# A change to a kernel

A Trainium2 kernel in Tile. Each change is traced through the code before it is run; then its result is given, and at the end why.

## The inputs

From the reference program:

~~~python
D_MODEL = 1024
BATCH = 1
SEQ = 512
DEPTH = 1
SSD_EXPAND = 2
SSD_D_INNER = SSD_EXPAND * D_MODEL
SSD_HEAD_DIM = 64
SSD_N_HEADS = SSD_D_INNER // SSD_HEAD_DIM
SSD_N_GROUPS = 4
SSD_D_STATE = 128
SSD_CONV = 4
SSD_CHUNK = 128
SSD_CONV_DIM = SSD_D_INNER + 2 * SSD_N_GROUPS * SSD_D_STATE
ATT_HEAD_DIM = 64
ATT_N_HEADS = D_MODEL // ATT_HEAD_DIM
ATT_N_KV = 4
ATT_WINDOW = 128
ATT_BLOCK = 128
ATT_SCALE = ATT_HEAD_DIM ** -0.5
ROPE_THETA = 500000.0
ROPE_DIM = ATT_HEAD_DIM // 4
MOE_N_GROUPS = 8
MOE_EXPERTS_PER_GROUP = 8
MOE_N_EXPERTS = MOE_N_GROUPS * MOE_EXPERTS_PER_GROUP
MOE_TOP_K = 2
MOE_D_FF = 256
MOE_BLOCK = 128
RMS_EPS = 1e-6
COL_Z = SSD_D_INNER
COL_XBC = SSD_CONV_DIM
COL_DT = SSD_N_HEADS
COL_Q = ATT_N_HEADS * ATT_HEAD_DIM
COL_K = ATT_N_KV * ATT_HEAD_DIM
COL_V = ATT_N_KV * ATT_HEAD_DIM
COL_GATE = D_MODEL
IN_COLS = COL_Z + COL_XBC + COL_DT + COL_Q + COL_K + COL_V + 2 * COL_GATE
DEPTH_2 = 2
N_META = 16
BLOCK_Q = 128
SB_HEADS = 16
EPS = 1e-6
def setup_inputs(seed=0):
    out = dict(first_inputs(seed))
    for name, value in second_inputs(seed + 1).items():
        if name != "x":
            out[name + "_2"] = value
    return out
def setup_inputs(seed=0):
    import zlib
    import numpy as np
    out = dict(_drawn_inputs(seed))
    spreads = {}
    factors = {'ssd_norm_g': 2.845,
     'q_norm_g': 8.0,
     'k_norm_g': 7.701,
     'sinks': 64.0,
     'b_router_group': 4.063,
     'b_router_expert': 4.328,
     'kv_norm_g_2': 2.823,
     'kv_k_norm_g_2': 6.59,
     'b_norm_g_2': 5.737,
     'b_q_norm_g_2': 5.703,
     'b_subln_g_2': 3.027}
    for name, (base, spread) in spreads.items():
        noise = np.random.default_rng([zlib.crc32(name.encode()), seed]).standard_normal(out[name].shape)
        drawn = base * np.exp(spread * noise) if base else spread * noise
        out[name] = __import__('jax').numpy.asarray(drawn.astype(out[name].dtype))
    for name, factor in factors.items():
        out[name] = (out[name] * factor).astype(out[name].dtype)
    return out
~~~

## The kernel

This version passes the check below. Parts that the changes do not touch are left out, as marked.

~~~python
# ... lines 1 to 5 stand in the diff
from concourse import mybir
F32 = mybir.dt.float32
F32R = mybir.dt.float32r
BF16 = mybir.dt.bfloat16
I32 = mybir.dt.int32
AF = mybir.ActivationFunctionType
ALU = mybir.AluOpType
AX = mybir.AxisListType
ET = mybir.EngineType
PSUM = bass.MemoryType.PSUM
DRAM = bass.MemoryType.DRAM
D = 1024
T1 = 512
T2 = 528
# ... lines 20 to 49 left out
class K:
    def __init__(self, ctx, tc, I, O):
        self.ctx, self.tc, self.nc, self.I, self.O = ctx, tc, tc.nc, I, O
        self.evac_n = 0
        self.mw, self.morder = {}, [(0, 0), (0, 1), (0, 2), (1, 0), (1, 1), (2, 0), (2, 1), (3, 0), (3, 1), (1, 2), (2, 2)] + [
            x for e in range(4, 64) for x in ((e, 0), (e, 1), (e - 1, 2))] + [(63, 2)]
        self.setup()
    def setup(self):
        tc, ctx, nc = self.tc, self.ctx, self.nc
        self.cp = ctx.enter_context(tc.tile_pool(name="cst", bufs=1))
        self.st = ctx.enter_context(tc.tile_pool(name="st", bufs=1))
        self.gp = ctx.enter_context(tc.tile_pool(name="gp", bufs=1))
        self.ps = ctx.enter_context(tc.tile_pool(name="ps", bufs=1, space=PSUM))
        self.dr = ctx.enter_context(tc.tile_pool(name="dr", bufs=1, space=DRAM))
# ... lines 64 to 71 left out
        self.xs = ExitStack()
        self.xp = self.xs.enter_context(tc.tile_pool(name="xp", bufs=1, side="right"))
# ... lines 74 to 77 left out
    NRAW, NSPL = 3, 2
    mn = 0
    def S(self, dt=F32, name="s"):
        return self.act.tile([128, self.slot], dt, tag="s", bufs=self.NS, name=name)
    def P(self, tag="m", bufs=6, name="pm"):
        return self.ps.tile([128, 512], F32, tag=tag, bufs=bufs, name=name)
    def pin(self, ins):
        return self.tc.keep_in_program_order(ins)
    @property
    def PV(self):
        k = self
        class Pinned:
            def __getattr__(self, name):
                f = getattr(k.nc.vector, name)
                return lambda *a, **kw: k.pin(f(*a, **kw))
# ... lines 93 to 99 left out
    def load(self, src, w):
        nc = self.nc
        raw = self.st.tile([128, 2112], F32, tag="raw", bufs=self.NRAW, name="raw")
        nc.sync.dma_start(raw[:, :w], src)
        return raw
    def load_split(self, src, w, K=8, raw=None, g=None):
        nc = self.nc
        raw = self.load(src, w) if raw is None else raw
        if g is not None:
            for x in (slice(0, K // 2), slice(K // 2, K)):
                r3 = raw[:, :w].rearrange("p (k c) -> p k c", k=K)[:, x]
                nc.gpsimd.tensor_tensor(r3, r3, g[:, x].unsqueeze(2).to_broadcast([128, K // 2, w // K]), op=ALU.mult)
        h = self.st.tile([128, 2112], F32R, tag="wh", bufs=self.NSPL, name="wh")
        l = self.st.tile([128, 2112], F32R, tag="wl", bufs=self.NSPL, name="wl")
        for x in (slice(0, w // 2), slice(w // 2, w)):
# ... lines 115 to 120 stand in the diff
        self.split_to(h[:, :w], l[:, :w], src, scale)
        return h, l
    def split_to(self, h, l, src, scale=None):
        nc = self.nc
        if scale is None:
            nc.scalar.activation(h, src, AF.Copy)
            nc.vector.tensor_tensor(l, src, h.bitcast(F32), op=ALU.subtract)
        else:
            nc.scalar.activation(h, src, AF.Copy, scale=scale)
            nc.vector.scalar_tensor_tensor(l, src, scale, h.bitcast(F32), op0=ALU.mult, op1=ALU.subtract)
    def mm3(self, out, ah, al, bh, bl, K=8, start=True, stop=True):
        for _ in self.mm3s(out, ah, al, bh, bl, K, K, start, stop):
            pass
    def mm3s(self, out, ah, al, bh, bl, K, step, start=True, stop=True):
        n = 3 * K
        i = 0
        for k in range(K):
# ... lines 138 to 150 stand in the diff
            self.nc.vector.tensor_copy(out, in_)
        else:
            self.nc.scalar.activation(out, in_, AF.Copy)
    def rsqrt(self, out, ss, scale, n, name="rs", rows=128):
        nc = self.nc
        v = self.sm.tile([128, 80], F32, tag="rsv", bufs=2, name=name + "v")[0:rows, :n]
        y = self.sm.tile([128, 80], F32, tag="rsy", bufs=2, name=name + "y")[0:rows, :n]
        t = self.sm.tile([128, 80], F32, tag="rst", bufs=2, name=name + "t")[0:rows, :n]
        nc.vector.tensor_scalar(v, ss, scale, EPS, op0=ALU.mult, op1=ALU.add)
        nc.scalar.activation(y, v, AF.Ln)
        nc.scalar.activation(y, y, AF.Exp, scale=-0.5)
# ... lines 162 to 164 left out
    def bc_row(self, src, w, name):
        t = self.cp.tile([128, w], F32, name=name)
        self.nc.gpsimd.dma_start(t, bass.AP(tensor=src.tensor, offset=src.offset, ap=[[0, 128], [1, w]]))
        return t
    def small(self, src, shape, name, dt=F32):
        t = self.cp.tile(shape, dt, name=name)
        self.nc.sync.dma_start(t, src)
        return t
    def weave(self, main, fills, per_step):
        due = 0.0
        for w in main:
            due = min(due, 4.0) + (per_step if per_step is not None else w)
            while due > 0 and fills:
                c = next(fills[0], None)
                if c is None:
                    fills.pop(0)
                else:
                    due -= c
    def rest(self, fills):
        for f in fills:
            for _ in f:
                pass
# ... lines 187 to 190 left out
    def block1_body(self):
        nc, tc, I = self.nc, self.tc, self.I
# ... lines 193 to 195 left out
        for t in range(4):
            xt.append([self.S(name="xa")[:, :512] for _ in range(2)])
# ... lines 198 to 200 left out
        raw0 = [self.load(I["w_xbc"][0], 2048)]
# ... lines 202 to 218 left out
        for k in range(8):
            hh.append(self.X("hh"))
            hl.append(self.X("hl"))
            self.split_to(hh[k], hl[k], ph[k], g1[:, k:k + 1])
# ... lines 223 to 233 left out
        for name, shape in (("xbc_d", [24, 128, 512]), ("bk_d", [4, 128, 512]), ("z_d", [16, 128, 512]),
                            ("gate_d", [2, 512, 1024]), ("oT_d", [8, 128, 512])):
            setattr(self, name, self.dr.tile(shape, F32, name=name))
        self.wide = 2
        self.rest([self.dense_x(conv, 0, 4, raw0)])
        cs = self.sincos(posi)
        dq = [[self.S(name="dq") for _ in range(3)] for _ in range(4)]
        dtr = sm.tile([128, 4, 32], F32, name="dtr")
        for u in range(6):
            w = 264 if u < 4 else 256
            src = I["w_dq264"][u] if u < 4 else I["w_dq256"][u - 4]
            wh, wl = self.load_split(src, 8 * w)
            for t in range(4):
                p = self.PD()
                ts = slice(t * 128, (t + 1) * 128)
                self.mm3(p[:, :w], lambda k: hh[k][:, ts], lambda k: hl[k][:, ts], lambda k: wh[:, k], lambda k: wl[:, k])
                self.evac(dq[t][u // 2][:, (u % 2) * 256:(u % 2 + 1) * 256], p[:, :256])
# ... lines 251 to 255 left out
        fills = [self.dense_x(conv, 4, 12), self.dense_z(0, 4)]
        self.weave(self.swa(dq, qkg, snk, cs), fills, None)
        self.rest(fills)
        acc = [[None] * 2 for _ in range(4)]
        ya = [[None] * 2 for _ in range(4)]
        del hh, hl
        fills = [self.dense_z(4, 8), self.dense_g()]
        self.wide = 1
        self.weave(self.ssd(dskT, sgT, acc, ya, fills), fills, None)
        self.wide = 2
        self.rest(fills)
        x2 = [[self.S(name="x2") for _ in range(2)] for _ in range(4)]
        th = [[self.S(name="th")[:, :512] for _ in range(2)] for _ in range(4)]
# ... lines 269 to 274 left out
        N = self.norm2_prep()
# ... lines 276 to 285 left out
        step = 0
        for _ in self.ssd_out(3, self.last_norm, acc):
# ... lines 288 to 296 left out
        for n in range(4):
            wh, wl = self.load_split(I["w_out"][n], 2048)
# ... lines 299 to 322 left out
    def norm2_prep(self):
        nc, sm, I = self.nc, self.sm, self.I
        self.x2_d = self.dr.tile([512, 1024], F32, name="x2_d")
        nc.gpsimd.tensor_copy(self.ltb, self.c[:, C_LT:C_LT + 128])
        N = dict(g2=[self.S(name="g2")[:, :512] for _ in range(2)], h2={})
        for i in range(2):
            src = I["norm2_g"]
# ... lines 330 to 372 left out
        hT = []
# ... lines 374 to 406 left out
    def router(self):
        nc, pool, rt, CAP = self.nc, self.mt, self.rt, self.CAP
        lg = self.lg
        V = nc.vector
        T = lambda shape, name, dt=F32: rt.tile(shape, dt, name=name)
        K = lambda shape, name, dt=F32: pool.tile(shape, dt, name=name)
# ... lines 413 to 421 left out
        V.tensor_reduce(el, el4, axis=AX.X, op=ALU.add)
        v1, oh1, f1 = self.first_max(el, 8, "a")
        el2 = T([128, 4, 8], "el2")
        V.scalar_tensor_tensor(el2, oh1, NEG, el, op0=ALU.mult, op1=ALU.add)
        v2, oh2, f2 = self.first_max(el2, 8, "b")
        oh = T([128, 4, 8], "oh12")
        V.tensor_tensor(oh, oh1, oh2, op=ALU.add)
# ... lines 429 to 462 left out
        V.tensor_scalar(slot, rank, float(CAP), 8192.0, op0=ALU.is_ge, op1=ALU.mult)
        V.tensor_tensor(eid, eid, rank, op=ALU.add)
        V.tensor_tensor(slot, slot, eid, op=ALU.add)
# ... lines 466 to 469 left out
        V = self.PV
# ... lines 471 to 474 left out
        V.tensor_tensor(sta, cum, cnt, op=ALU.subtract)
# ... lines 476 to 482 left out
        V.tensor_reduce(pg, e, axis=AX.X, op=ALU.add)
        V.reciprocal(pg, pg)
        V.tensor_scalar(s, e2, 1.0, None, op0=ALU.add)
        V.reciprocal(s, s)
        gw = self.gw = [K([128, 4], "gw0"), K([128, 4], "gw1")]
        V.tensor_tensor(gw[0], s, pg, op=ALU.mult)
        V.tensor_tensor(gw[1], gw[0], e2, op=ALU.mult)
        ab = []
        for k in range(2):
            for t in range(4):
                A, B = [rt.tile([128, n], F32, tag="A" + x, bufs=8, name="A" + x) for x, n in (("a", CAP), ("b", 64))]
# ... lines 494 to 507 left out
        V.tensor_tensor(pos, pos, rank, op=ALU.add)
    def moe(self):
        nc, tc, I, CAP = self.nc, self.tc, self.I, self.CAP
        V = nc.vector
        pool = tc.tile_pool
        with pool(name="mt", bufs=1) as self.mt, pool(name="mr", bufs=1) as self.mr, pool(name="mp", bufs=1) as self.mp, ExitStack() as ys:
# ... lines 514 to 537 left out
            W = self.W0
            old = None
            xg = self.xgs[0]
            for e in range(64):
                g, i = divmod(e, GE)
                A = (xg[:, :, i], W)
# ... lines 544 to 550 left out
                if e < 63:
                    W = self.expert_w(e + 1)
# ... lines 553 to 598 left out
        V = self.PV
# ... lines 600 to 604 left out
        V = nc.vector
# ... lines 606 to 617 left out
    def combine_begin(self, hT):
        nc, I = self.nc, self.I
        V = nc.vector
        with self.tc.tile_pool(name="x2p", bufs=1, side="right") as xp:
            prow = self.mp.tile([128, 4, 256], F32R, tag="perm", bufs=2, name="prow").rearrange("p a b -> p (a b)").bitcast(F32)
            for k in range(2):
                pr = self.P()
                for t in range(4):
                    A = xp.tile([128, 128], F32, tag="dg", bufs=2, name="dg")
# ... lines 627 to 658 left out
    def combine(self, hT, PT):
        nc = self.nc
        V = nc.vector
        with self.tc.tile_pool(name="cb", bufs=1, side="right") as cb:
# ... lines 663 to 683 left out
    def overflow(self):
        nc, tc, I, CAP = self.nc, self.tc, self.I, self.CAP
        NB, NM = 1024 // CAP + 1, 511 // CAP + 1
        V = nc.vector
        pa, tab, ph, pq, py, po = [self.P() for _ in range(6)]
        w = self.mp.tile([128, 4, 256], F32R, tag="perm", bufs=2, name="ow").rearrange("p a b -> p (a b)").bitcast(F32)
        hid = self.mp.tile([CAP, 256], F32, tag="sg", bufs=2, name="ohid")
        hT = self.mp.tile([128, 2 * CAP], F32, tag="hT", bufs=2, name="ohT")
        xt = self.mp.tile([128, 512], F32, tag="lo", bufs=2, name="oxt")[:, :8 * CAP]
        idx = self.c[:, C_IOTA:C_IOTA + 64]
        with tc.If(self.full > CAP):
            with tc.tile_pool(name="ov", bufs=1) as ov:
# ... lines 696 to 722 left out
                for k in range(2):
# ... lines 724 to 734 left out
                    for t in range(4):
                        A = ov.tile([128, CAP], F32, tag="oA", bufs=2, name="oA")
# ... lines 737 to 745 left out
                with tc.For_i(0, n, 1) as i:
# ... lines 747 to 754 left out
                    for k, (bp, pp) in enumerate(places):
                        V.tensor_scalar(inb[k], bp, ci, None, op0=ALU.is_equal)
                        for t in range(4):
                            A = perm[t] if k == 0 else ov.tile([128, CAP], F32, tag="oA", bufs=2, name="oA")
# ... lines 759 to 789 left out
        for _ in range(n):
# ... lines 791 to 800 left out
        return pool.tile([128, 2112], F32, tag="raw", bufs=b, name="mraw")[:, :2048]
    def moe_raw(self, e, j):
        while (e, j) not in self.mw:
            self.moe_load(1)
        return self.mw.pop((e, j))
    def expert_w(self, e):
        nc = self.nc
        first = e == 0
        W = []
        for i in range(2):
            raw = self.moe_raw(e, i)
            h, l = [self.st.tile([128, 2112], F32R, tag=x, bufs=self.NSPL, name="m" + x)[:, :2048] for x in ("wh", "wl")]
            for k, c in enumerate((slice(0, 1024), slice(1024, 2048))):
# ... lines 814 to 816 left out
                eng = nc.gpsimd if first or i and (k if e == 1 else e > 2 and not k) else self.PV if e == 2 else nc.vector
# ... lines 818 to 820 left out
    def expert_m(self, A, p, i):
        xc, W = A
# ... lines 823 to 827 left out
        V = nc.vector
# ... lines 829 to 840 left out
        hT = self.mp.tile([128, 2 * CAP], F32, tag="hT", bufs=2, name="hT")
# ... lines 842 to 851 left out
        py = self.P()
# ... lines 853 to 967 left out
        self.oT = {}
# ... lines 969 to 982 left out
    def swa_scores(self, dq, qT, kT, kv, n, mask, snk):
        nc, sm = self.nc, self.sm
        k0 = 0 if n else 128
        nk = 256 - k0
        ks = slice((n - 1) * 128 + k0, (n + 1) * 128)
        qs = slice(n * 128, (n + 1) * 128)
# ... lines 989 to 1009 left out
        nm = sm.tile([128, 4], F32, tag="nm", bufs=3, name="nm")
# ... lines 1011 to 1037 left out
    def swa_values(self, dq, kv, n, w):
        nc = self.nc
        qs = slice(n * 128, (n + 1) * 128)
# ... lines 1041 to 1053 left out
    def dense_x(self, conv, u0, u1, raws=()):
# ... lines 1055 to 1064 left out
        for u in range(u0, u1):
            wh, wl = self.load_split(self.I["w_xbc"][u], 2048, raw=raws.pop(0) if raws else None)
# ... lines 1067 to 1076 left out
    def dense_z(self, u0, u1):
        nc = self.nc
        z_d = self.z_d
        for u in range(u0, u1):
            wh, wl = self.load_split(self.I["w_z"][u], 2048)
            for i in range(2):
                p = self.PD()
                cs = slice(i * 128, (i + 1) * 128)
# ... lines 1085 to 1090 left out
    def dense_g(self):
        nc = self.nc
        gate_d = self.gate_d
        for which in range(2):
            for n in range(4):
                wh, wl = self.load_split(self.I["w_gate_in"][4 * which + n], 2048)
# ... lines 1097 to 1105 left out
    def attn_out(self, ya):
# ... lines 1107 to 1119 left out
        for n in range(4):
            wh, wl = self.load_split(self.I["w_attn_out"][n], 2048)
            for t in range(4):
# ... lines 1123 to 1129 left out
                cs = slice((n % 2) * 256, (n % 2 + 1) * 256)
                nc.vector.scalar_tensor_tensor(ya[t][n // 2][:, cs], th[t][:, cs], 1.0, p[:, :256], op0=ALU.add, op1=ALU.mult)
                yield 1
    def ssd_out(self, g, st, acc):
        nc = self.nc
        yh, yl, rg = st["yh"], st["yl"], st["rg"]
        for n in range(2):
            wh, wl = self.load_split(self.I["w_ssd_out"][2 * g + n], 2048)
            wh = wh.rearrange("p (k a) c -> p k (a c)", a=2)
            wl = wl.rearrange("p (k a) c -> p k (a c)", a=2)
# ... lines 1140 to 1166 left out
    def conv_tile(self, wh, wl, i, cw):
        nc = self.nc
        p = self.PD()
        cs = slice(i * 128, (i + 1) * 128)
# ... lines 1171 to 1183 left out
    def ssd(self, dskT, sgT, acc, ya, fills):
        todo = norm = None
        G, bc = self.ssd_load(0), self.ssd_bc(0, 0)
        for g in range(4):
            for c in range(4):
                A = self.ssd_a(g, c, G)
# ... lines 1190 to 1216 left out
    def ssd_load(self, g):
        nc = self.nc
        BT, CT, Bk = self.S(name="BT"), self.S(name="CT"), self.S(name="Bk")
        xs = [self.S(name="xs") for _ in range(4)]
# ... lines 1221 to 1226 left out
    def ssd_bc(self, g, c):
        out = []
        for hf in range(2):
            out.append(self.S(name="bc")[:, :512])
            src = self.acT[8 * g + 4 * hf:8 * g + 4 * hf + 4, c * 128:(c + 1) * 128]
            self.nc.sync.dma_start(out[hf].rearrange("p (j d) -> p j d", d=128), src.partition_broadcast(128))
        return out
    def ssd_a(self, g, c, G):
# ... lines 1235 to 1239 left out
        A = {}
        p = self.P()
        for i in range(4):
            nc.tensor.transpose(p[:, i * 128:(i + 1) * 128], G["xs"][i][:, ct], self.ident)
# ... lines 1244 to 1271 left out
    def ssd_b(self, g, c, G, A, dskT):
# ... lines 1273 to 1277 left out
        py = self.P()
# ... lines 1279 to 1287 left out
        if c < 3:
            pst = self.P()
            nc.tensor.matmul(pst, lhsT=G["Bk"][:, ct], rhs=A["xde"], start=True, stop=True)
            new = self.S(name="prev")[:, :512]
# ... lines 1292 to 1297 left out
        for i in range(4):
            x = G["xs"][i][:, ct]
            nc.vector.scalar_tensor_tensor(x, x, dskT[:, 4 * g + i:4 * g + i + 1],
                                           py[:, i * 128:(i + 1) * 128], op0=ALU.mult, op1=ALU.add)
    def ssd_norm(self, g, G, sgT):
# ... lines 1303 to 1305 left out
        for i in range(4):
            y = G["xs"][i][:, :512]
            z = G["z"].pop(0)
# ... lines 1309 to 1311 left out
            if sq is None:
# ... lines 1313 to 1316 left out
            h, l = self.split(y, scale=sgT[:, ti:ti + 1])
            yh.append(h)
            yl.append(l)
        return dict(yh=yh, yl=yl, sq=sq)
    def ssd_rms(self, st):
        nc, sm = self.nc, self.sm
        sq = st.pop("sq")
# ... lines 1324 to 1329 left out
        st["rg"] = rg
# ... lines 1331 to 1336 left out
    H = ((0, 256), (256, 528))
    HX = ((16, 272), (272, 528))
    def block2_body(self, hT):
        nc, I = self.nc, self.I
# ... lines 1341 to 1344 left out
        nc.scalar.activation(ge, self.c[:, C_GE:C_GE + 128], AF.Copy)
        nc.scalar.activation(lt, self.c[:, C_LT:C_LT + 128], AF.Copy)
        self.ge, self.lt = ge, lt
        self.tc.keep_in_program_order(nc.scalar.preload_act_table_set("natural_log_exp_and_others"))
        with self.tc.tile_pool(name="la", bufs=1) as self.la:
            hT, N = self.layer_a(hT, gcol["a_norm_g"], gcol["mlp_g0"])
        N = self.mlp(hT, N, 0)
        del hT
        with self.tc.tile_pool(name="wtp", bufs=1) as self.wtp:
            hT, N = self.layer_b(N, gcol["b_norm_g"], gcol["kv_norm_g"], gcol["mlp_g1"])
        self.mlp(hT, N, 1)
    def norm_begin(self, g, d=None, cols=(0, T2)):
        return {"g": g, "d": d, "xs": ([], []), "acc": [None, None], "cols": slice(*cols)}
    def norm_tile(self, N, k, h):
        nc = self.nc
        c = N["cols"]
        if N["d"] is not None:
# ... lines 1362 to 1366 left out
        if N["acc"][x] is None:
# ... lines 1368 to 1371 left out
    def norm_split(self, N, k, h):
        c = N["cols"]
        xh, xl = self.S(F32R, name="hh"), self.S(F32R, name="hl")
        g = N["g"]
        self.split_to(xh[:, c], xl[:, c], h[:, c], None if g is None else g[:, k:k + 1])
        N["xs"][0].append(xh)
        N["xs"][1].append(xl)
    def norm_end(self, N, tiles, row=True):
        nc, sm = self.nc, self.sm
        V = nc.vector
# ... lines 1382 to 1385 left out
        if row:
            v, y, t = self.S(name="rmv"), self.S(name="rb"), self.S(name="rmt")
            for a, b in self.H:
# ... lines 1389 to 1401 left out
        for i, (a, b) in enumerate(tiles):
            nc.tensor.matmul(pc[0:b - a, i:i + 1], lhsT=acc[:, a:b], rhs=self.ones[:, 0:1], start=True, stop=True)
        full = [i for i, (a, b) in enumerate(tiles) if b - a == 128]
        V.tensor_copy(ss[:, full[0]:full[-1] + 1], pc[:, full[0]:full[-1] + 1])
        for i, (a, b) in enumerate(tiles):
            if i not in full:
                V.tensor_copy(ss[0:b - a, i:i + 1], pc[0:b - a, i:i + 1])
        self.rsqrt(rc, ss, 1.0 / D, n)
        return y, rc
    def proj_T(self, W, xs, i, spans, done):
        wh, wl = W
        xh, xl = xs
        cs = slice(i * 128, (i + 1) * 128)
        for a, b in spans:
            p = self.PD()
# ... lines 1417 to 1422 stand in the diff
        xh, xl = xs
        a, b = tile_
        p = self.PD()
        self.mm3(p[0:b - a, :256], lambda k: xh[k][:, a:b], lambda k: xl[k][:, a:b], lambda k: wh[:, k], lambda k: wl[:, k])
        done(p[0:b - a, :256])
    KB = [(0, 128), (128, 256), (256, 384), (384, 512), (512, 528)]
    def layer_a(self, hT, g, g1):
        V = self.nc.vector
        h_d = self.H_d("h_d")
        N = self.norm_begin(g, h_d)
# ... lines 1433 to 1485 stand in the diff
        return self.hp.tile([128, T2], F32, tag="h", bufs=8, name=name)
    def unspill(self, d, k, h):
        self.nc.sync.dma_start(h, d[k])
        return h
# ... lines 1490 to 1537 stand in the diff
        a, o = slice(64 * (j % 2), 64 * (j % 2) + 64), slice(64 - 64 * (j % 2), 128 - 64 * (j % 2))
        q, k = S["q"][j // 2], S["k"][j // 2]
        qs, ks = [self.la.tile([128, T2], F32R, tag="qk", bufs=7, name=x) for x in ("qs", "ks")]
# ... lines 1541 to 1570 stand in the diff
        lo = 64 * (j % 2)
        k0, k1 = self.KB[b]
        nk, n = k1 - k0, T2 - k0
        qs, ks, kl = S["qk", j]
        st = 0 if b < 2 else 256
        z, t = self.S(name="zs"), self.S(name="zt")
# ... lines 1577 to 1588 stand in the diff
                x = a + nk
            if x < e:
                V.tensor_copy(z[0:nk, x - st:e - st], p[0:nk, x - w0:e - w0])
        zz, tt = z[0:nk, pad:pad + n], t[0:nk, pad:pad + n]
# ... lines 1593 to 1604 stand in the diff
        hg, j = head
        z, sh, sl, st, pad, nk, n = S.pop(("a", j, b))
        if b == 4:
            self.R = [self.P(), self.P()]
        R = self.R
        vv = S["v"][b][0:nk, :, j]
        halves = ((0, 0, 256), (1, 256, 528)) if b < 2 else ((1, 256, 528),)
        first = {4: (1,), 1: (0,)}.get(b, ())
        last = b == 0
        for i, a, e in halves:
            for x, m in enumerate((sh, sl)):
                self.mm(R[i][:, :e - a], lhsT=self.ge[0:nk], rhs=m[0:nk, a - st:e - st],
                        start=i in first and x == 0, stop=x == 1, skip_group_check=True)
        for i, a, e in halves:
            x = max(a, self.KB[b][0])
            V.tensor_tensor(z[0:nk, x - st:e - st], z[0:nk, x - st:e - st], R[i][0:nk, x - a:e - a], op=ALU.subtract)
        zh, zl = self.S(F32R, name="zh"), self.S(F32R, name="zl")
        if pad:
# ... lines 1623 to 1631 stand in the diff
                for x, m in enumerate((sh, sl)):
                    self.mm(R[i][:, :e - a], lhsT=self.lt[0:nk], rhs=m[0:nk, a - st:e - st], start=False, stop=False, skip_group_check=True)
        def values():
            if b == 4:
                self.o = [self.P(), self.P()]
            o = self.o
            for i, a, e in halves:
                for x in (1, 0) if last else (0, 1):
# ... lines 1640 to 1651 stand in the diff
        nc, I = self.nc, self.I
        V = nc.vector
        last = layer == 1
        tl = [(16 + 128 * i, 144 + 128 * i) for i in range(4)]
        xs = N["xs"]
        spans = self.HX if last else self.H
        off = spans[0][0]
        w = spans[-1][1] - off
        N1 = None if last else self.norm_begin(None, self.H_d("h_d"))
        self.wide = 2
        for c in range(4):
            hid = ([], [])
            for u in range(4):
                W = self.load_split(I["mlp_w_in"][layer, 4 * c + u], 2048)
                for i in range(2):
                    h, l = self.S(F32R, name="vh"), self.S(F32R, name="vl")
                    hid[0].append(h)
                    hid[1].append(l)
# ... lines 1670 to 1674 left out
                    for _ in self.proj_T(W, xs, i, spans, done):
                        pass
                    self.split_to(h[:, :w], l[:, :w], r[:, :w])
                if c == 0 and u == 1:
# ... lines 1679 to 1682 left out
                    else:
# ... lines 1684 to 1686 left out
                        acc = [self.S(name="acc") for _ in range(8)]
                if last and c == 0 and u == 2:
                    acc = [[self.S(name="acc")[:, :512] for _ in range(2)] for _ in range(4)]
                    for t, (a, b) in enumerate(tl):
                        for i in range(2):
# ... lines 1692 to 1694 left out
                            self.evac(acc[t][i], p)
            if c == 3:
                del xs
            for u in range(4):
                W = self.load_split(I["mlp_w_out"][layer, 4 * c + u], 2048)
                if last:
                    for t in range(4):
# ... lines 1702 to 1704 left out
                        self.proj_tok(W, hid, (128 * t, 128 * t + 128), done)
                        if c == 3 and u % 2:
                            nc.sync.dma_start(self.O[128 * t:128 * t + 128, 512 * (u // 2):512 * (u // 2) + 512], acc[t][u // 2])
                else:
                    for i in range(2):
                        k = 2 * u + i
                        d, h = acc[k], hT[k]
                        def done(s, p):
                            x = slice(*s)
                            if c == 0:
                                self.evac(d[:, x], p)
# ... lines 1716 to 1719 left out
                        for _ in self.proj_T(W, hid, i, spans, done):
                            pass
# ... lines 1722 to 1730 left out
    def layer_b(self, N, bg, kvg, g1):
        nc, I = self.nc, self.I
        V = nc.vector
        xs, h_d = N["xs"], N["d"]
# ... lines 1735 to 1742 left out
        V.tensor_scalar(qg, qg, 0.125, None, op0=ALU.mult)
        qT = [self.H8("qT")[:, :512] for _ in range(8)]
        kT = [self.S(name="kT") for _ in range(8)]
        vt = [[None] * 2 for _ in range(5)]
        def q_half(half):
            tk = []
            return (self.qk_proj(I["b_w_q"], half, xs, self.XT[1:], tk, bg),
                    self.qk_prep(tk, self.XT[1:], half, r, qg, qT, 1, 16))
        def k_half(half, late=None):
            tk = []
            return (self.qk_proj(I["kv_w"], half, xs, self.XT, tk, kvg, late),
                    self.qk_prep(tk, self.XT, half, r, kg, kT, 0, 0))
        def both(a, b):
            for x in a:
                next(b, None)
                yield x
            yield from b
        proj, prep = k_half(0, late)
        self.rest([proj])
        proj, prep2 = q_half(0)
        self.rest([both(proj, prep), both(self.v_tok(0, xs, r, vt, kvg), prep2)])
        proj, prep = k_half(1)
        proj2, prep2 = q_half(1)
        fills = [self.v_tok(1, xs, r, vt, kvg), proj, both(proj2, prep), both(self.v_tok(2, xs, r, vt, kvg), prep2),
                 self.v_tok(3, xs, r, vt, kvg)]
        names = list(fills)
        oh, ol = [], []
        ho = []
# ... lines 1771 to 1773 left out
        def out_early():
            for k in range(8):
                ho.append(self.unspill(h_d, k, self.H8() if k < 4 else self.S(name="hS")))
            yield from self.out_proj(I["b_w_o"], 0, 4, oh, ol, ho, ((0, 256), (256, 512)), 16)
        def attn():
            todo, outs = [], []
            def step():
# ... lines 1781 to 1809 left out
        hT = [ho[k] if k < 4 else self.H8() for k in range(8)]
        self.wide = 2
        N = self.norm_begin(g1, cols=(16, T2))
# ... lines 1813 to 1815 left out
    def v_tok(self, u, xs, r, vt, g):
        V = self.nc.vector
        rc = r["c"]
        W = self.load_split(self.I["kv_w"][4 + u], 2048, g=g)
# ... lines 1820 to 1828 left out
        nc, sm, I = self.nc, self.sm, self.I
        V = nc.vector
# ... lines 1831 to 1836 left out
        V.tensor_reduce(s, pr, axis=AX.X, op=ALU.add)
# ... lines 1838 to 1840 left out
        V.tensor_scalar(lam, lam, init, None, op0=ALU.add)
# ... lines 1842 to 1844 left out
    def qk_proj(self, wsrc, half, xs, tiles, tk, g, late=None):
        for b in tiles:
            tk.append(self.S(name="tk")[:, :512])
        for u in range(2):
            W = self.load_split(wsrc[2 * half + u], 2048, g=g)
# ... lines 1850 to 1859 left out
        V = nc.vector
# ... lines 1861 to 1889 left out
    def diff_scores(self, h, i, qT, kT, lam):
        nc, sm = self.nc, self.sm
        V = nc.vector
# ... lines 1893 to 1898 left out
        nm = sm.tile([128, 2], F32, tag="dnm", bufs=3, name="dnm")
        dd = sm.tile([128, 2], F32, tag="ddd", bufs=3, name="ddd")
        ps = {}
# ... lines 1902 to 1929 left out
    def diff_T(self, h, i, w):
# ... lines 1931 to 1934 left out
        qs = slice(i * 128, (i + 1) * 128)
# ... lines 1936 to 1944 left out
        V = nc.vector
# ... lines 1946 to 1963 left out
        V.tensor_tensor(t, r, r, op=ALU.mult)
        V.scalar_tensor_tensor(t, sq, -0.5, t, op0=ALU.mult, op1=ALU.mult)
        V.scalar_tensor_tensor(r, t, 1.5, r, op0=ALU.add, op1=ALU.mult)
        V.tensor_tensor(r, o, r, op=ALU.mult)
# ... lines 1968 to 1971 left out
def units(w, width=256):
    K, N = w.shape
# ... lines 1974 to 2016 left out
    for n, src in (("a_norm_g", "a_norm_g_2"), ("kv_norm_g", "kv_norm_g_2"), ("b_norm_g", "b_norm_g_2")):
# ... lines 2018 to 2049 left out
~~~

## The check

Each version is built for the chip and then run in the instruction-level simulator with its race detector on. The run must end, and the outputs must be finite and agree with the reference within bounds. A version can fail by a data race, a semaphore race, a deadlock, NaN or inf, wrong values, a read of memory that it has not written, or a refusal by the build. The simulator fills memory that was never written with NaN and refuses most reads of bytes that still belong to an earlier tile. Tile gives a tile its slot at its first write; tiles of one tag take their slots in the order in which the code first writes them, while other ready work may be reordered; a deadlock over slots is found when the kernel is built.

## Change 1, to the kernel above

~~~diff
--- before.py
+++ after.py
@@ -1,5 +1,5 @@
 import math
-from contextlib import ExitStack
+from contextlib import ExitStack, contextmanager
 import numpy as np
 import concourse.bass as bass
 import concourse.tile as tile
@@ -115,6 +115,34 @@
             nc.scalar.activation(h[:, x], raw[:, x], AF.Copy)
             nc.vector.tensor_tensor(l[:, x], raw[:, x], h[:, x].bitcast(F32), op=ALU.subtract)
         return h[:, :w].rearrange("p (k c) -> p k c", k=K), l[:, :w].rearrange("p (k c) -> p k c", k=K)
+    def ahead(self, units):
+        self.units = units
+        self.unit = None
+        self.start_unit()
+    def start_unit(self):
+        self.unit = None
+        if self.units:
+            src, w, K = self.units.pop(0)
+            raw = self.load(src, w)
+            h = self.st.tile([128, 2112], F32R, tag="wh", bufs=self.NSPL, name="wh")
+            l = self.st.tile([128, 2112], F32R, tag="wl", bufs=self.NSPL, name="wl")
+            def pieces():
+                for i in range(0, w, w // 4):
+                    x = slice(i, i + w // 4)
+                    self.nc.scalar.activation(h[:, x], raw[:, x], AF.Copy)
+                    self.nc.vector.tensor_tensor(l[:, x], raw[:, x], h[:, x].bitcast(F32), op=ALU.subtract)
+                    yield
+            self.unit = [t[:, :w].rearrange("p (k c) -> p k c", k=K) for t in (h, l)], pieces()
+    def tick(self):
+        if self.unit is not None:
+            next(self.unit[1], None)
+    def take(self):
+        W, p = self.unit
+        for _ in p:
+            pass
+        self.start_unit()
+        return W
+    unit = None
     def split(self, src, w=T1, scale=None, eng="v"):
         nc = self.nc
         h, l = self.S(F32R, name="xh"), self.S(F32R, name="xl")
@@ -138,13 +166,25 @@
             for a, b in ((ah, bh), (ah, bl), (al, bh)):
                 self.mm(out, lhsT=a(k), rhs=b(k), start=start and i == 0, stop=stop and i == n - 1)
                 i += 1
-            if k % step == step - 1:
+            if k % step == step - 1 or k == K - 1:
                 yield
-    ppe = False
     def mm(self, *a, **kw):
-        x = self.nc.tensor.matmul(*a, **kw)
-        if self.ppe:
-            self.pin(x)
+        self.nc.tensor.matmul(*a, **kw)
+    @contextmanager
+    def in_order(self, *engines):
+        nc, pin = self.nc, self.pin
+        class Engine:
+            def __init__(self, e):
+                self.e = e
+            def __getattr__(self, name):
+                f = getattr(self.e, name)
+                return lambda *a, **kw: pin(f(*a, **kw))
+        class Core:
+            def __getattr__(self, name):
+                return Engine(getattr(nc, name)) if name in engines else getattr(nc, name)
+        self.nc = Core()
+        yield
+        self.nc = nc
     def evac(self, out, in_):
         self.evac_n += 1
         if self.evac_n % 2:
@@ -1417,6 +1457,8 @@
             for x, _ in enumerate(self.mm3s(p[:, :b - a], lambda k: wh[:, k, cs], lambda k: wl[:, k, cs], lambda k: xh[k][:, a:b], lambda k: xl[k][:, a:b], 8, 4)):
                 if x:
                     done((a, b), p[:, :b - a])
+                else:
+                    self.tick()
                 yield 0.5
     def proj_tok(self, W, xs, tile_, done):
         wh, wl = W
@@ -1433,53 +1475,74 @@
         for k in range(8):
             self.norm_tile(N, k, hT[k])
         xs = N["xs"]
-        self.o_d = self.dr.tile([8, 128, 528], F32, name="o_d")
+        self.o_d = self.dr.tile([2, 8, 128, 528], F32, name="o_d")
         r = {}
         def late():
             r["k"], r["c"] = self.norm_end(N, self.KB)
             r["q"] = self.S(name="rq")
             V.tensor_scalar(r["q"], r["k"], 0.125, None, op0=ALU.mult)
         sets = [{} for _ in range(4)]
+        W = self.I["a_w_o"]
+        self.ahead([(self.I["a_w_qkv"][i + hg], 2048, 8) for hg in range(4) for i in (0, 4, 8)] + [(W[u][:, :1280], 1280, 5) for u in range(4)]
+                   + [(W[u][:, 1280:], 768, 3) for u in range(4)])
         self.rest([self.qkv(0, xs, r, sets[0], late)])
         del hT, N
         ho = {}
         heads = [(hg, j) for hg in range(4) for j in range(4)]
-        fills = []
-        self.ppe = True
-        self.late_v = None
+        pin = self.in_order("tensor")
+        pin.__enter__()
+        fills = [self.qkv(hg, xs, r, sets[hg]) for hg in (1, 2, 3)]
+        self.late_v, self.late_a, self.o67 = [], None, []
+        o = [], []
+        def loads(k0, k1, to=None):
+            for k in range(k0, k1):
+                for x, y in zip(o, self.load_o(k, None if to is None else to[2 * k:2 * k + 2])):
+                    x.append(y)
+                yield 0.2
         for t in range(17):
             hg, j = heads[t] if t < 16 else (4, 0)
-            if j == 0:
+            if 0 < hg < 4 and j < 2:
+                while ("ready", "v")[j] not in sets[hg]:
+                    if next(fills[0], None) is None:
+                        fills.pop(0)
+            if t == 13:
                 self.rest(fills)
-                if hg < 3:
-                    fills = [self.qkv(hg + 1, xs, r, sets[hg + 1])]
-            if hg == 3 and j == 0:
                 del xs
                 r.clear()
-            if hg == 3 and j == 1:
-                fills = [self.out_early(h_d, ho)]
-            self.weave(self.sb_pair(sets, heads[t - 1] if t else None, heads[t] if t < 16 else None, heads[t + 1] if t < 15 else None), fills, 0.6)
-        self.late_v()
-        self.late_v = None
-        self.ppe = False
+                fills = [self.out_early(h_d, ho, o)]
+            if t == 11:
+                raw = self.st.tile([128, 2112], F32R, tag="raw", bufs=self.NRAW, name="ohl").rearrange("p (a c) -> p a c", a=4)
+                to = [self.hp.tile([128, T2], F32R, tag="h", bufs=8, name="ohl") for _ in range(4)] + [raw[:, x] for x in range(4)]
+                fills.insert(0, loads(0, 4, to))
+            if t == 12:
+                fills.insert(0, loads(4, 5))
+            self.weave(self.sb_pair(sets, heads[t - 1] if t else None, heads[t] if t < 16 else None, heads[t + 1] if t < 15 else None), fills, 0.7)
+        for f in self.late_v:
+            f()
         self.rest(fills)
-        o = [self.load_o(k) for k in (6, 7)]
+        pin.__exit__(None, None, None)
+        o = self.o67
+        self.oT = None
         hT = [self.H8() for _ in range(8)]
         self.wide = 2
         N = self.norm_begin(g1)
-        self.rest([self.out_proj(self.I["a_w_o"], 6, 8, [x[0] for x in o], [x[1] for x in o], ho["h"], self.H, 0, hT, N)])
+        self.rest([self.out_proj(self.I["a_w_o"], 5, 8, [x[0] for x in o], [x[1] for x in o], ho["h"], self.H, 0, hT, N)])
         self.wide = 0
         return hT, N
-    def load_o(self, k):
-        o = self.S(name="oTr")
-        self.nc.sync.dma_start(o, self.o_d[k])
-        return self.split(o, w=528)
-    def out_early(self, h_d, ho):
-        yield 1
-        o = [self.load_o(k) for k in range(6)]
-        yield 1
+    def load_o(self, k, to=None):
+        o = [self.S(name="oTr") for _ in range(2)]
+        for x in range(2):
+            self.nc.sync.dma_start(o[x], self.o_d[x, k])
+        return self.add_o(o, self.nc.vector, to)
+    def add_o(self, o, eng, to=None):
+        eng.tensor_tensor(o[0], o[0], o[1], op=ALU.add)
+        if to is None:
+            return self.split(o[0], w=528)
+        self.split_to(*to, o[0])
+        return to
+    def out_early(self, h_d, ho, o):
         ho["h"] = [self.unspill(h_d, k, self.S(name="hS")) for k in range(8)]
-        yield from self.out_proj(self.I["a_w_o"], 0, 6, [x[0] for x in o], [x[1] for x in o], ho["h"], self.H, 0)
+        yield from self.out_proj(self.I["a_w_o"], 0, 5, *o, ho["h"], self.H, 0)
     def H_d(self, name):
         return self.dr.tile([8, 128, 528], F32, name=name)
     def H8(self, name="hT"):
@@ -1490,48 +1553,51 @@
     def out_proj(self, src, k0, k1, xh, xl, hT, spans, off, out=None, N=None):
         V = self.nc.vector
         for u in range(4):
-            wh, wl = self.load_split(src[u][:, 256 * k0:256 * k1], 256 * (k1 - k0), k1 - k0)
+            wh, wl = self.take() if self.unit is not None else self.load_split(src[u][:, 256 * k0:256 * k1], 256 * (k1 - k0), k1 - k0)
             for i in range(2):
                 h = hT[2 * u + i]
                 d = (out or hT)[2 * u + i]
                 cs = slice(i * 128, (i + 1) * 128)
                 for a, b in spans:
                     p = self.PD()[:, :b - a]
-                    for x, _ in enumerate(self.mm3s(p, lambda k: wh[:, k, cs], lambda k: wl[:, k, cs], lambda k: xh[k][:, a:b], lambda k: xl[k][:, a:b], k1 - k0, (k1 - k0) // 2)):
+                    for x, _ in enumerate(self.mm3s(p, lambda k: wh[:, k, cs], lambda k: wl[:, k, cs], lambda k: xh[k][:, a:b], lambda k: xl[k][:, a:b], k1 - k0, (k1 - k0 + 1) // 2)):
                         if not x:
+                            self.tick()
                             yield 0.0625 * (k1 - k0)
                     V.tensor_tensor(d[:, a + off:b + off], p, h[:, a + off:b + off], op=ALU.add)
                     if b == spans[-1][1] and N is not None:
                         self.norm_tile(N, 2 * u + i, d)
                     yield 0.0625 * (k1 - k0)
     def qkv(self, hg, xs, r, out, late=None):
-        V = self.nc.vector
         for nm, base in (("q", 0), ("k", 4)):
-            W = self.load_split(self.I["a_w_qkv"][base + hg], 2048)
+            W = self.take()
             out[nm] = []
             for i in range(2):
                 t = self.H8(nm + "T")
                 out[nm].append(t)
                 def done(s, p):
                     if r:
-                        V.tensor_tensor(t[:, s[0]:s[1]], p, r[nm][:, s[0]:s[1]], op=ALU.mult)
+                        self.nc.vector.tensor_tensor(t[:, s[0]:s[1]], p, r[nm][:, s[0]:s[1]], op=ALU.mult)
                     else:
                         self.evac(t[:, s[0]:s[1]], p)
                 yield from self.proj_T(W, xs, i, self.H, done)
             if not r:
                 late()
                 for t in out[nm]:
-                    V.tensor_tensor(t, t, r[nm], op=ALU.mult)
+                    self.nc.vector.tensor_tensor(t, t, r[nm], op=ALU.mult)
         out["ready"] = True
-        W = self.load_split(self.I["a_w_qkv"][8 + hg], 2048)
-        out["v"] = [self.S(F32R, name="v")[:, :512].rearrange("p (h x d) -> p x h d", h=4, x=2) for _ in self.KB]
+        W = self.take()
+        v = [self.S(F32R, name="v")[:, :512].rearrange("p (h x d) -> p x h d", h=4, x=2) for _ in self.KB]
         rc = r["c"]
         for b, tl in enumerate(self.KB):
             n = tl[1] - tl[0]
             def done(p):
-                h, l = [out["v"][b][0:n, x] for x in range(2)]
+                h, l = [v[b][0:n, x] for x in range(2)]
                 self.split_to(h, l, p.rearrange("p (h d) -> p h d", h=4), rc[0:n, b:b + 1])
             self.proj_tok(W, xs, tl, done)
+            self.tick()
+            if b == 4:
+                out["v"] = v
             yield 1
     def sb_split(self, S, j):
         nc = self.nc
@@ -1541,30 +1607,45 @@
         if j % 2 == 0:
             S["kl"] = self.la.tile([128, T2], F32R, tag="qk", bufs=7, name="kl")
         kl = S["kl"]
+        S["qk", j] = qs, ks, kl
         nc.scalar.activation(qs[a], q[a], AF.Copy)
         nc.gpsimd.tensor_tensor(qs[o], q[a], qs[a].bitcast(F32), op=ALU.subtract)
+        yield
         nc.scalar.activation(ks[a], k[a], AF.Copy)
         nc.scalar.activation(ks[o], k[a], AF.Copy)
         nc.gpsimd.tensor_tensor(kl[a], k[a], ks[a].bitcast(F32), op=ALU.subtract)
-        S["qk", j] = qs, ks, kl
     def sb_pair(self, sets, old, new, nxt):
         if new is not None and ("qk", new[1]) not in sets[new[0]]:
-            self.sb_split(sets[new[0]], new[1])
+            for _ in self.sb_split(sets[new[0]], new[1]):
+                pass
+        more = iter(())
         for b in (4, 3, 2, 1, 0):
-            v = None
+            v = a = None
             if old is not None:
                 v = self.sb_b(sets[old[0]], old, b)
                 next(v)
             if new is not None:
-                self.sb_a(sets[new[0]], new[1], b)
-            if b == 2 and nxt is not None and "ready" in sets[nxt[0]]:
-                self.sb_split(sets[nxt[0]], nxt[1])
+                a = self.sb_a(sets[new[0]], new[1], b)
+                next(a)
+            if self.late_a is not None:
+                next(self.late_a, None)
+            if v is not None:
+                next(v)
+            if a is not None:
+                next(a)
+            self.late_a = a
+            if v is not None:
+                next(v)
+            if b == 3 and nxt is not None and "ready" in sets[nxt[0]]:
+                more = self.sb_split(sets[nxt[0]], nxt[1])
+            next(more, None)
             yield 1
-            if self.late_v is not None:
-                self.late_v()
-                self.late_v = None
+            if len(self.late_v) > 1:
+                self.late_v.pop(0)()
             if v is not None:
-                self.late_v = next(v)
+                self.late_v.append(next(v))
+        for _ in more:
+            pass
     def sb_a(self, S, j, b):
         nc = self.nc
         V = nc.vector
@@ -1577,12 +1658,20 @@
         sh, sl = self.S(F32R, name="sph"), self.S(F32R, name="spl")
         pad = k0 - st
         mask = self.c[0:nk, C_SBM:C_SBM + nk]
+        ps = []
         spans = [(k0, 256), (256, 528)] if b < 2 else [(k0, 528)]
         for a, e in spans:
             w0 = a if b == 4 else max(st if a < 256 else 256, min(a, e - 256))
             p = self.P()
             self.mm(p[0:nk, :e - w0], lhsT=ks[:, k0:k1], rhs=qs[:, w0:e], start=True, stop=False)
             self.mm(p[0:nk, :e - w0], lhsT=kl[lo:lo + 64, k0:k1], rhs=qs[lo:lo + 64, w0:e], start=False, stop=True)
+            ps.append((p, a, e, w0))
+        S["a", j, b] = (z, sh, sl, st, pad, nk, n)
+        if pad:
+            nc.gpsimd.memset(sh[0:nk, 0:pad].bitcast(F32), 0.0)
+            nc.gpsimd.memset(sl[0:nk, 0:pad].bitcast(F32), 0.0)
+        yield
+        for p, a, e, w0 in ps:
             x = a
             if a == k0:
                 V.tensor_tensor(z[0:nk, a - st:a - st + nk], p[0:nk, a - w0:a - w0 + nk], mask, op=ALU.add)
@@ -1593,12 +1682,9 @@
         V.tensor_scalar(tt, zz, 40.0, None, op0=ALU.min)
         nc.scalar.activation(tt, tt, AF.Exp)
         nc.scalar.activation(tt, tt, AF.Ln, bias=1.0)
+        yield
         V.tensor_tensor(tt, tt, zz, op=ALU.max)
-        if pad:
-            nc.gpsimd.memset(sh[0:nk, 0:pad].bitcast(F32), 0.0)
-            nc.gpsimd.memset(sl[0:nk, 0:pad].bitcast(F32), 0.0)
         self.split_to(sh[0:nk, pad:pad + n], sl[0:nk, pad:pad + n], tt)
-        S["a", j, b] = (z, sh, sl, st, pad, nk, n)
     def sb_b(self, S, head, b):
         nc = self.nc
         V = nc.vector
@@ -1623,9 +1709,11 @@
             nc.gpsimd.memset(zh[0:nk, 0:pad].bitcast(F32), 0.0)
             nc.gpsimd.memset(zl[0:nk, 0:pad].bitcast(F32), 0.0)
         zc = slice(pad, pad + n)
+        yield
         nc.scalar.activation(z[0:nk, zc], z[0:nk, zc], AF.Exp)
+        yield
         nc.scalar.activation(zh[0:nk, zc], z[0:nk, zc], AF.Copy)
-        nc.gpsimd.tensor_tensor(zl[0:nk, zc], z[0:nk, zc], zh[0:nk, zc].bitcast(F32), op=ALU.subtract)
+        (V if hg == 3 and j == 3 else nc.gpsimd).tensor_tensor(zl[0:nk, zc], z[0:nk, zc], zh[0:nk, zc].bitcast(F32), op=ALU.subtract)
         yield
         if not last:
             for i, a, e in halves:
@@ -1640,12 +1728,22 @@
                     self.mm(o[i][0:64 if x else 128, :e - a], lhsT=vv[:, 0] if x else vv, rhs=(zh, zl)[x][0:nk, a - st:e - st],
                             start=i in first and not x, stop=last and not x, skip_group_check=True)
             if last:
+                h = 4 * hg + j
+                if h > 9:
+                    r = slice(64 * (h % 2), 64 * (h % 2) + 64)
+                    if h % 2 == 0:
+                        self.oT = [self.S(name="oT") for _ in range(2)]
+                    for i, (a, e) in enumerate(self.H):
+                        for x in range(2):
+                            self.evac(self.oT[x][r, a:e], o[i][64 * x:64 * x + 64, :e - a])
+                    if h % 2:
+                        self.o67.append(self.add_o(self.oT, V))
+                    return
                 oT = self.S(name="oT")
                 for i, (a, e) in enumerate(self.H):
-                    nc.scalar.activation(oT[0:64, a:e], o[i][64:128, :e - a], AF.Copy)
-                    V.tensor_tensor(oT[0:64, a:e], o[i][0:64, :e - a], oT[0:64, a:e], op=ALU.add)
-                h = 4 * hg + j
-                nc.sync.dma_start(self.o_d[h // 2, 64 * (h % 2):64 * (h % 2) + 64], oT[0:64])
+                    self.evac(oT[:, a:e], o[i][:, :e - a])
+                for x in range(2):
+                    nc.sync.dma_start(self.o_d[x, h // 2, 64 * (h % 2):64 * (h % 2) + 64], oT[64 * x:64 * x + 64])
                 self.o = None
         yield values
     def mlp(self, hT, N, layer):
~~~

### Trace

1. The hunks in the diff's order.
 - Import of `contextmanager`.
 - `ahead/start_unit/tick/take`: weights loaded one unit early through tags "raw" (3), "wh" and "wl" (2 each).
 - `mm3s` also yields at `k == K - 1`. `mm` loses `ppe`; `in_order` replaces `self.nc` by a proxy that pins chosen engines.
 - `proj_T` ticks after its first half.
 - `layer_a`: `o_d` becomes [2, 8, 128, 528], all `qkv` fills go in one list, `loads` uses tags "h" and "raw", and `late_v` is a list.
 - `load_o/add_o/out_early/out_proj`: K split 5 + 3.
 - `qkv`: `take()`, and `out["v"]` is published last.
 - `sb_split/sb_pair/sb_a/sb_b`: more yields; the last three head pairs stay in SBUF.

2. Unit order. The list gives for each hg the indices hg, 4+hg, 8+hg: q, k, v, 12 units of 2048. Then come four `W[u][:, :1280]` with K=5 and four `W[u][:, 1280:]` with K=3. `qkv` takes q, k, v in that order, and the fills run one after another. `out_proj(…, 0, 5)` takes four units, `out_proj(…, 5, 8)` the last four. Widths are 5*256 = 1280 and 3*256 = 768; quarters are 512, 320 and 192, all exact. After the 20th take `self.unit` is None, so the later `out_proj` of layer_b falls to `load_split`, and `tick` in the MLP does nothing. This matches.

3. Can wh/wl deadlock with 2 slots? Unit n+1's pieces are emitted while unit n multiplies, and they need the slot of n-1. Every matmul of n-1 is emitted before `take()` of n returns. `take` also finishes its pieces before the weights are read. No cycle.

4. `mm3s` yields. K=5 with step 3 yields at k=2 and k=4 (the added clause); K=3 with step 2 at k=1 and k=2; K=4 with step 2 at 1 and 3, with no duplicate. `enumerate` thus gives x=0 and x=1, and the add from PSUM runs after the last matmul. `mm3` only drains the generator.

5. Do fills overrun the 8 "h" slots? A `qkv` costs 4+4+5 = 13; a pair gives 5*0.7 = 3.5, up to 4 on v's unit yields. By the end of t=3 about 14 is spent, so hg 2's first q tile needs hg 0's q[0] slot. That tile's last reader is `sb_split` of head 1, emitted during t=0. qkv(3) starts near t=7 and needs hg 1's q[0], read for heads 4 and 5 by t=4. The second q and k tiles of hg 1 are read by t=6. Each release precedes its request.

6. At t=11 four "ohl" tiles of tag "h" are added. hg 2's four tiles were last read by `sb_split` of head 11, emitted in t=10, and hg 3's q and k (cost up to 34) are already written. 4+4 = 8 fits. The raw "ohl" tile is 4*528 = 2112 wide and holds one of 3 raw slots, leaving two for the unit loads. `sets` and `to` keep Python references, but the earlier passing structure keeps sixteen q/k tiles in `sets` over the same 8 slots, so references do not hold slots; the final eight `H8` tiles get theirs after the early projection.

7. Is `v` there in time? `sb_b` reads `S["v"]` first at j=1 of its hg, and the loop over `("ready", "v")[j]` drains fills until the name exists. `loads` in front of the list is simply run and popped. At t=13 `rest(fills)` completes the loads before `out_early`, so both lists in `o` hold k=0..4.

8. `sb_b` now yields four times: after the memsets, after Exp, after zl, then `values`. `sb_pair` calls `next(v)` three times, then appends the fourth. The counts agree. `sb_a` has parts 1 and 2 in one step, and part 3 runs as `late_a` in the following step. Block 0's sh/sl are finished at b=4 of the next pair, four steps before `sb_b` block 0 reads them; block 4's are finished at b=3 of their own pair. At t=16 `late_a` still runs at b=4. Every reader follows its writer.

9. `late_v` pops when its length exceeds 1, so a `values` runs two steps late. The two remaining after t=16 are called explicitly. `self.o` is set by the b=4 call and used by the following four in order. For k=4, head 9's last `values` runs at t=11, b=3, while `loads(4, 5)` starts at t=12. Heads 0 to 7 end by t=9, before `loads(0, 4)`. The DRAM tile's dependencies are tracked by Tile.

10. PSUM tag "m", 6 banks. At b=3: new `R[1]` (`R[0]` is first written at b=1), old o two, one score tile. Old o is read out when block 0's `values` pops there; the new o is first written at b=2. At b=1: R two, `o[1]` one (`o[0]` is first written by block 1's `values`, two steps later), scores two, five in all. The next step's score tiles wait on part 2 of this step, emitted earlier. Pinning TensorE in program order adds no backward wait.

11. Values of the outputs. Block sums put both zh parts and zl's product into rows 0:64 and the v-low product into 64:128. The old code added the halves from PSUM; the new code evacuates both and adds from SBUF. For heads 10 to 15, `evac` copies `o[i][64*x:64*x+64]` into rows r of two tiles; after an even and an odd head all 128 rows and 528 columns are written. `add_o` then yields k = 5, 6, 7, the range of the last `out_proj`. Both inputs of the add start at partition 0, so the quadrant hazard in the Trainium skill's VectorE page does not arise. GpSimd gets no PSUM operand: its memsets and zl work in SBUF, as that skill's PSUM page requires.

12. `qk` tag: two tiles per head and kl per pair; current plus next head is at most 6 of 7. `S["qk", j]` is set before the split's yield, but `next(more, None)` at b=2 finishes the writes before the next pair reads them.

13. Tag "s": delayed zh/zl, `oTr` and the two halves add a few live tiles over the old peak, while `xs` frees sixteen by t=13. `NS` stands in a left-out line, so the total cannot be formed; no cycle shows in the printed order.

14. Weighing: names, shapes, unit order, yields and PSUM counts close. The riskiest new access is the "ohl" reuse of "h" and "raw" slots at t=11, closed by head 11's `sb_split` in t=10. The open risk is slot pressure on tag "s". The forecast is that the check is passed.

Verdict before the run: it passes the check (chance of passing: 77 in 100).

### Result

The version passed the check.

## Why change 1 passed

A near version produced NaN or inf:

~~~text
NonfiniteError: o_d_15121 has 33792 nan elements, 50%
~~~

From that version to this one (the hunks that bear on the fault; 4 others are left out):

~~~diff
--- before.py
+++ after.py
@@ -1509,8 +1510,12 @@
                 del xs
                 r.clear()
-                fills = [loads(0, 6), self.out_early(h_d, ho, o)]
-            if t == 12 and 0:
-                fills.insert(0, loads(0, 0))
-            self.weave(self.sb_pair(sets, heads[t - 1] if t else None, heads[t] if t < 16 else None, heads[t + 1] if t < 15 else None), fills, 0.6)
+                fills = [self.out_early(h_d, ho, o)]
+            if t == 11:
+                raw = self.st.tile([128, 2112], F32R, tag="raw", bufs=self.NRAW, name="ohl").rearrange("p (a c) -> p a c", a=4)
+                to = [self.hp.tile([128, T2], F32R, tag="h", bufs=8, name="ohl") for _ in range(4)] + [raw[:, x] for x in range(4)]
+                fills.insert(0, loads(0, 4, to))
+            if t == 12:
+                fills.insert(0, loads(4, 5))
+            self.weave(self.sb_pair(sets, heads[t - 1] if t else None, heads[t] if t < 16 else None, heads[t + 1] if t < 15 else None), fills, 0.7)
         for f in self.late_v:
             f()
@@ -1522,19 +1527,21 @@
         self.wide = 2
         N = self.norm_begin(g1)
-        self.rest([self.out_proj(self.I["a_w_o"], 6, 8, [x[0] for x in o], [x[1] for x in o], ho["h"], self.H, 0, hT, N)])
+        self.rest([self.out_proj(self.I["a_w_o"], 5, 8, [x[0] for x in o], [x[1] for x in o], ho["h"], self.H, 0, hT, N)])
         self.wide = 0
         return hT, N
-    def load_o(self, k):
+    def load_o(self, k, to=None):
         o = [self.S(name="oTr") for _ in range(2)]
         for x in range(2):
             self.nc.sync.dma_start(o[x], self.o_d[x, k])
-        return self.add_o(o, self.nc.vector)
-    def add_o(self, o, eng):
+        return self.add_o(o, self.nc.vector, to)
+    def add_o(self, o, eng, to=None):
         eng.tensor_tensor(o[0], o[0], o[1], op=ALU.add)
-        return self.split(o[0], w=528)
+        if to is None:
+            return self.split(o[0], w=528)
+        self.split_to(*to, o[0])
+        return to
     def out_early(self, h_d, ho, o):
-        yield 1
         ho["h"] = [self.unspill(h_d, k, self.S(name="hS")) for k in range(8)]
-        yield from self.out_proj(self.I["a_w_o"], 0, 6, [x[0] for x in o], [x[1] for x in o], ho["h"], self.H, 0)
+        yield from self.out_proj(self.I["a_w_o"], 0, 5, *o, ho["h"], self.H, 0)
     def H_d(self, name):
         return self.dr.tile([8, 128, 528], F32, name=name)
@@ -1723,5 +1730,5 @@
             if last:
                 h = 4 * hg + j
-                if h > 11:
+                if h > 9:
                     r = slice(64 * (h % 2), 64 * (h % 2) + 64)
                     if h % 2 == 0:
~~~

The place that broke in the near version is DRAM tile `o_d`. Its last writes sit in `values`, which `self.late_v.pop(0)()` runs two steps late. The code decides the case: a load emitted before the write has no earlier write to wait for.

In the near version heads 10 and 11 still went to `o_d` (`if h > 11`), and `loads(0, 6)` headed the fills at t=13. Head 11 is `old` at t=12, so its block 0 `values` runs at t=13, b=3, after that step's yield. At 0.6 per yield and 0.2 per load, the b=4 yield emitted k=0 to 2 and the b=3 yield k=3 to 5. So k=5 was loaded just before head 11's write. The message fits: 33792 = 64*528, half of a 128*528 slab, which is one head's rows. It names `o_d` but not the load; k=5 follows from this count, which takes the near version's `t == 13`, its cost per load and its two-step queue, none of them printed, to be as in this version.

Here `if h > 9` keeps heads 10 to 15 in SBUF, and `self.o67.append(self.add_o(self.oT, V))` supplies k=5, 6, 7 to `out_proj(…, 5, 8, …)`. Only k=0 to 4 are read from `o_d`. Head 7's last write is emitted at t=9, before `loads(0, 4, to)` at t=11. Head 9's is emitted at t=11, before `loads(4, 5)` at t=12.

On a chip. No chip run of this version is shown, and a pass in the simulator leaves that open.

The trace in hindsight. The forecast was right. Step 9 decided it: it ran the two-step delay of `late_v` and set heads 7 and 9 against the two load points.

Step 11 is false in "both zh parts and zl's product into rows 0:64". With `lhsT=vv[:, 0] if x else vv`, rows 0:64 get high v times zh plus high v times zl; zh's product with low v goes to rows 64:128. Its "added the halves from PSUM" is also inexact: the old code first copied `o[i][64:128, :e - a]` into `oT[0:64, a:e]`, and only the other half was read from PSUM by the add.

Step 14's "The riskiest new access is the "ohl" reuse" points away from the place that failed in the near version, the `o_d` load order.

Step 13 rested on the left-out `NS`; the pass settles that the build found no deadlock on tag "s".

To carry over. When write-outs are deferred through a queue and loads of the same DRAM tile are woven in as fills, count the step at which the last deferred write is emitted and check that every load of those rows is emitted later.
